# A change to a kernel

A Trainium2 kernel in Tile for eight cores. Each change is traced through the code before it is run; then its result is given, and at the end why.

## The inputs

From the reference program:

~~~python
D_MODEL = 1024
BATCH = 1
SEQ = 256
DEPTH = 2
GRID_W = 64
CTX_LEN = 256
HEAD_DIM = 128
FNET_GROUPS = 4
FNET_GROUP_DIM = 64
FNET_WIDTH = FNET_GROUPS * FNET_GROUP_DIM
GQA_Q_HEADS = 6
GQA_KV_HEADS = 2
GQA_GROUP = GQA_Q_HEADS // GQA_KV_HEADS
AB_IN_WIDTH = FNET_WIDTH + (GQA_Q_HEADS + 2 * GQA_KV_HEADS) * HEAD_DIM
AB_OUT_WIDTH = FNET_WIDTH + GQA_Q_HEADS * HEAD_DIM
ROPE_THETA = 10000.0
Q_BLOCK = 128
NA_HEADS = 8
NA_WIDTH = NA_HEADS * HEAD_DIM
NA_KH = 8
NA_KW = 16
NA_ROWS_PER_BLOCK = Q_BLOCK // GRID_W
NEG_INF = -1e30
N_EXPERTS = 64
TOP_K = 8
EXPERT_DIM = 256
SHARED_DIM = 256
ROUTE_SCALE = 2.5
MOE_BLOCK = 128
DN_ALPHA = (2 * DEPTH) ** 0.25
DN_BETA = (8 * DEPTH) ** -0.25
N_EVEN = (DEPTH + 1) // 2
N_ODD = DEPTH // 2
LN_EPS = 1e-6
RMS_EPS = 1e-6
kernel_name = "hybrid_fourier_gqa_natten_moe_deepnorm"
_drawn_inputs = setup_float32
def setup_float32(seed: int = 0) -> dict:
    key = jax.random.key(0)
    ks = iter(jax.random.split(key, 32))
    D = D_MODEL
    def nrm(shape, scale):
        return jax.random.normal(next(ks), shape, jnp.float32) * scale
    return {
        "x": nrm((BATCH, SEQ, D), 1.0),
        "c": nrm((BATCH, D), 1.0),
        "ctx": nrm((BATCH, CTX_LEN, D), 1.0),
        "c_ctx": nrm((D,), 1.0),
        "w_mod": nrm((DEPTH, D, 6 * D), 0.5 * D ** -0.5),
        "b_mod": nrm((DEPTH, 6 * D), 0.02),
        "ln1_g": 1.0 + nrm((DEPTH, D), 0.05),
        "ln1_b": nrm((DEPTH, D), 0.02),
        "ln2_g": 1.0 + nrm((DEPTH, D), 0.05),
        "ln2_b": nrm((DEPTH, D), 0.02),
        "ab_w_in": nrm((N_EVEN, D, AB_IN_WIDTH), D ** -0.5),
        "ab_w_fnet": nrm((N_EVEN, FNET_GROUPS, FNET_GROUP_DIM, FNET_GROUP_DIM), FNET_GROUP_DIM ** -0.5),
        "ab_q_norm": 1.0 + nrm((N_EVEN, HEAD_DIM), 0.05),
        "ab_k_norm": 1.0 + nrm((N_EVEN, HEAD_DIM), 0.05),
        "ab_w_out": nrm((N_EVEN, AB_OUT_WIDTH, D), AB_OUT_WIDTH ** -0.5 * DN_BETA),
        "na_w_in": nrm((N_ODD, D, 3 * NA_WIDTH), D ** -0.5),
        "na_rpb": nrm((N_ODD, NA_HEADS, 2 * NA_KH - 1, 2 * NA_KW - 1), 0.5),
        "na_w_out": nrm((N_ODD, NA_WIDTH, D), NA_WIDTH ** -0.5 * DN_BETA),
        "moe_w_router": nrm((DEPTH, D, N_EXPERTS), D ** -0.5),
        "moe_bias": nrm((DEPTH, N_EXPERTS), 0.01),
        "moe_w_gate": nrm((DEPTH, N_EXPERTS, D, EXPERT_DIM), D ** -0.5),
        "moe_w_up": nrm((DEPTH, N_EXPERTS, D, EXPERT_DIM), D ** -0.5),
        "moe_w_down": nrm((DEPTH, N_EXPERTS, EXPERT_DIM, D), EXPERT_DIM ** -0.5 * DN_BETA),
        "sh_w_gate": nrm((DEPTH, D, SHARED_DIM), D ** -0.5),
        "sh_w_up": nrm((DEPTH, D, SHARED_DIM), D ** -0.5),
        "sh_w_down": nrm((DEPTH, SHARED_DIM, D), SHARED_DIM ** -0.5 * DN_BETA),
    }
def setup_float32(seed=0):
    import zlib
    import numpy as np
    out = dict(_drawn_inputs(seed))
    spreads = {}
    factors = {'ctx': 3.64, 'ab_q_norm': 8.0, 'ab_k_norm': 8.0, 'na_rpb': 8.0}
    for name, (base, spread) in spreads.items():
        noise = np.random.default_rng([zlib.crc32(name.encode()), seed]).standard_normal(out[name].shape)
        drawn = base * np.exp(spread * noise) if base else spread * noise
        out[name] = __import__('jax').numpy.asarray(drawn.astype(out[name].dtype))
    for name, factor in factors.items():
        out[name] = (out[name] * factor).astype(out[name].dtype)
    return out
def setup_inputs():
    return {k: jnp.asarray(v).astype(jnp.bfloat16) for k, v in setup_float32(0).items()}
~~~

## The kernel

This version passes the check below. Parts that the changes do not touch are left out, as marked.

~~~python
import numpy as np
import ml_dtypes
import concourse.bass as bass
import concourse.tile as tile
from concourse import mybir
F32 = mybir.dt.float32
BF = mybir.dt.bfloat16
I32 = mybir.dt.int32
U32 = mybir.dt.uint32
AF = mybir.ActivationFunctionType
OP = mybir.AluOpType
AX = mybir.AxisListType
RG = [list(range(8))]
CHUNK = 128
ALL8 = ("core_a", "core_b", "hbm")
ALPHA = float((2 * 2) ** 0.25)
SCALE = float(128 ** -0.5)
BF_NP = ml_dtypes.bfloat16
def input_shard_spec():
    return {
        "w_mod": (None, None, ALL8),
        "b_mod": (None, ALL8),
        "moe_w_gate": (None, ALL8, None, None),
        "moe_w_up": (None, ALL8, None, None),
        "moe_w_down": (None, ALL8, None, None),
        "na_rpb": (None, ALL8, None, None),
    }
# ... lines 28 to 68 left out
    slot = np.arange(1, 129, dtype=np.float32)
# ... lines 70 to 85 left out
def kernel(tc, ins, outs):
# ... lines 87 to 90 left out
    with ExitStack() as st:
# ... lines 92 to 96 left out
        wk = phase.enter_context(tc.sbuf_pool(name="wkA", bufs=1))
        wk2 = phase.enter_context(tc.sbuf_pool(name="wkA2", bufs=2))
        psp = st.enter_context(tc.psum_pool(name="psp", bufs=6))
        psg = st.enter_context(tc.psum_pool(name="psg", bufs=1))
        def PS(name="ps"):
            return psp.tile([128, 512], F32, tag="ps", name=name)
        def PSB(name="psb"):
            return psp.tile([128, 1024], BF, tag="ps", name=name)
        def T(shape, dt, name, pool=con, **kw):
            return pool.tile(shape, dt, name=name, **kw)
        mult, add, sub = OP.mult, OP.add, OP.subtract
        V, S, G, P = nc.vector, nc.scalar, nc.gpsimd, nc.tensor
        pid = nc.sync.partition_id()
        pid = nc.sync.snap(pid)
        def after(dma, inst):
            tc.add_manual_dep(dma.ins, inst.ins.name,
                              mybir.DependencyInfo(mybir.DependencyClass.Sync, mybir.DependencyReason.DATA),
                              reason="load order")
        chain, gates, deep = [], [None], [2]
        def bulk(dst, src, gate=None):
            d = nc.sync.dma_start(dst, src)
            if gate is not None:
                gates[0] = gate
            if gates[0] is not None:
                after(d, gates[0])
            if len(chain) >= deep[0]:
                after(d, chain[-deep[0]])
            chain.append(d)
            return d
        vec = T([96, 128], BF, "vec")
        V.memset(vec[:], 0.0)
        ident = T([128, 128], BF, "ident")
# ... lines 129 to 132 left out
        GUB, DNB = 8, 8
        def gutile(shape, name):
            return wpool.tile(shape, BF, tag="gu", name=name, bufs=GUB)
# ... lines 136 to 157 left out
        zero = T([128, 1024], BF, "zero")
# ... lines 159 to 162 left out
        hdram = [nc.dram_tensor(f"hrows{l}", [8, 64 // (l + 1), 1024], BF) for l in range(2)]
        ydram = [[nc.dram_tensor(f"yrows{l}_{i}", [512 // (l + 1) + 128, 1024], BF) for i in range(2)] for l in range(2)]
        stk = [T([128, 64], BF, "stk0"), T([64, 32], BF, "stk1")]
# ... lines 166 to 174 left out
        shw = []
        nc.sync.dma_start(win[2][:, 0:4], wsrc[:, 0:4, 1024:1536])
        nc.sync.dma_start(win[2][:, 4:8], wsrc[:, 4:8, 1024:1536])
        def load_front(gate):
            nc.sync.dma_start(trig[:], tabs["trig"][bass.ds(pid * 128, 128), :].rearrange("p (c d) -> p c d", c=2))
            nc.sync.dma_start(perm[:], tabs["perm"][:, :])
            bulk(win[0][:], wsrc[:, :, 0:512], gate=gate)
            bulk(win[1][:], wsrc[:, :, 512:1024])
            nc.sync.dma_start(ft[:], tabs["ft"][bass.ds(pid * 64, 64), :].rearrange("p (c d) -> p c d", c=8))
            nc.sync.dma_start(bd[:], tabs["bd"][:, :].rearrange("p (c d) -> p c d", c=2))
            nc.sync.dma_start(wfn[:], ins["ab_w_fnet"][0].rearrange("(a g) c d -> (g c) a d", g=2))
# ... lines 186 to 204 left out
        def zero_rows(l, i, gate=None):
            for h in range(2 // (l + 1)):
                bulk(ydram[l][i][h * 256:(h + 1) * 256, :].rearrange("(a p) d -> p a d", p=128),
                     zero[:].unsqueeze(1).broadcast_to([128, 2, 1024]), gate=gate if h == 0 else None)
        def load_shared(l, gate=None):
            gu = gutile([128, 8, 2, 256], f"sgu{l}")
            bulk(gu[:, :, 0, :], ins["sh_w_gate"][l].rearrange("(k p) n -> p k n", p=128), gate=gate)
            bulk(gu[:, :, 1, :], ins["sh_w_up"][l].rearrange("(k p) n -> p k n", p=128))
            dn = wpool.tile([128, 2, 1024], BF, tag="dn", bufs=DNB, name=f"sdn{l}")
            bulk(dn[:], ins["sh_w_down"][l].rearrange("(k p) n -> p k n", p=128))
            shw.append((gu, dn))
        def load_gu(l, e, gate=None):
            gu = gutile([128, 8, 2, 256], f"gu{l}_{e}")
            bulk(gu[:, :, 0, :], ins["moe_w_gate"][l, e].rearrange("(k p) n -> p k n", p=128), gate=gate)
            bulk(gu[:, :, 1, :], ins["moe_w_up"][l, e].rearrange("(k p) n -> p k n", p=128))
            moe_w[l].append([gu, None])
        def load_dn(l, e):
            dn = wpool.tile([128, 2, 1024], BF, tag="dn", bufs=DNB, name=f"dn{l}_{e}")
            bulk(dn[:], ins["moe_w_down"][l, e].rearrange("(k p) n -> p k n", p=128))
            moe_w[l][e][1] = dn
        gtiles = [psg.tile([128, 512], F32, tag=f"g{i}", name=f"g{i}") for i in range(2)]
        ones = T([128, 128], BF, "ones")
# ... lines 227 to 238 left out
        warm = T([1, 1], BF, "warm")
# ... lines 240 to 246 left out
        def lnvec(i, l):
            o = 16 + 16 * i + 8 * l
            return vT[:, o:o + 8]
        xoT = T([128, 8, 64], F32, "xoT")
        def x_transpose():
            ps = PSB("xops")
            for k in range(8):
                P.transpose(ps[:, k * 64:(k + 1) * 64], xo[:, k * 128:(k + 1) * 128], ident[0:64, 0:64])
            V.tensor_copy(xoT[:], ps[:, 0:512].rearrange("p (k t) -> p k t", k=8))
# ... lines 256 to 270 left out
        def mod_vecs(l, al):
            mv = T([128, 6, 8, 2], F32, f"mv{l}")
            V.tensor_copy(mv[:].rearrange("p v k s -> p (v k) s"), al[:].rearrange("p r m s -> p (r m) s"))
            V.tensor_scalar(mv[:, 1], mv[:, 1], 1.0, None, add)
            return mv
        def folded(l, mv, vi, i, li, name):
            G_ = T([128, 8, 2], F32, f"G{name}")
            B_ = T([128, 8, 2], F32, f"B{name}")
            V.tensor_tensor(G_[:], mv[:, vi + 1], lnvec(i, li).unsqueeze(2).broadcast_to([128, 8, 2]), mult)
            V.tensor_tensor(B_[:], mv[:, vi + 1], lnvec(i + 1, li).unsqueeze(2).broadcast_to([128, 8, 2]), mult)
            V.tensor_tensor(B_[:], B_[:], mv[:, vi], add)
            return G_, B_
# ... lines 283 to 291 left out
        def modulate(dst, srct, mv, n_s, w):
            for s in range(n_s):
                sl = slice(s * w, (s + 1) * w)
                tmp = wrk.tile([128, 8, w], F32, tag="modtmp", name="modtmp")
                V.tensor_tensor(tmp[:], srct[:, :, sl], mv[:, 1, :, s:s + 1].broadcast_to([128, 8, w]), mult)
                V.tensor_tensor(dst[:, :, sl], tmp[:], mv[:, 0, :, s:s + 1].broadcast_to([128, 8, w]), add)
# ... lines 298 to 301 left out
        def project(ps, heads):
            for i, h in enumerate(heads):
                c0 = 256 + 128 * h
                j, o = c0 // 512, c0 % 512
                for k in range(8):
                    P.matmul(ps[:, i * 64:(i + 1) * 64], lhsT=win[j][:, k, o:o + 128], rhs=hoT[:, k, :],
                             start=(k == 0), stop=(k == 7))
        def rope(psv, nh, gain, name):
            g = T([128, 2, nh, 32], F32, f"{name}g", pool=wk)
            V.tensor_scalar(g[:].rearrange("p s h t -> p h s t"), psv.rearrange("p h (s t) -> p h s t", s=2),
                            gain, None, mult)
            rp = PS("rot")
            P.matmul(rp[:, 0:nh * 32], lhsT=perm[:], rhs=g[:, 0], start=True, stop=True)
            t1 = T([128, nh, 32], F32, f"{name}t1", pool=wk)
            V.tensor_tensor(t1[:], rp[:, 0:nh * 32].rearrange("p (h t) -> p h t", h=nh),
                            trig[:, 1:2, :].broadcast_to([128, nh, 32]), mult)
            V.tensor_tensor(g[:, 0], g[:, 0], trig[:, 0:1, :].broadcast_to([128, nh, 32]), mult)
            return g, t1
# ... lines 320 to 362 left out
        for i in range(4):
            P.matmul(psq[0:96, i:i + 1], lhsT=sqq[:, i // 2, 3 * (i % 2):3 * (i % 2) + 3, :].rearrange("p h t -> p (h t)"),
                     rhs=onec[:], start=True, stop=True)
        qg, qt1 = rope(pqv, 6, vT[:, 92:93], "q")
        qT = T([128, 2, 6, 32], BF, "qT", pool=wk)
        V.tensor_tensor(qT[:, 0], qg[:, 0], qt1[:], add)
        S.copy(qT[:, 1], qg[:, 1])
        rq = T([96, 4], F32, "rq", pool=wk)
        S.activation(rq[:], psq[0:96, 0:4], AF.Sqrt, bias=eps[0:96])
        S.activation(warm[:], rq[0:1, 0:1], AF.Exp)
        V.reciprocal(rq[:], rq[:])
        V.tensor_scalar(rq[:], rq[:], SCALE, None, mult)
# ... lines 375 to 383 left out
        for s in range(2):
            for g in range(2):
                i = 2 * s + g
                ps = PS("sc")
                n = 512 if s == 0 else 256
                kv = kall[:, :, g, :] if s == 0 else kall[:, :, g, 32:64]
                P.matmul(ps[0:96, 0:n], lhsT=qT[:, s, 3 * g:3 * g + 3, :].rearrange("p h t -> p (h t)"), rhs=kv,
                         start=True, stop=True)
                V.tensor_reduce(nmx[:, i:i + 1], ps[0:96, 0:n], axis=AX.X, op=OP.max)
                V.tensor_tensor(nmx[:, i:i + 1], nmx[:, i:i + 1], nrq[:, i:i + 1], mult)
                pb_ = T([96, 8, 64], BF, f"pb{g}", pool=wk) if s == 0 else pctx[g]
                dst = pb_[:] if s == 0 else pb_[:, :, 32:64]
                S.activation(dst, ps[0:96, 0:n].rearrange("p (r t) -> p r t", r=8), AF.Exp, bias=nmx[:, i:i + 1],
                             scale=rq[:, i:i + 1], accum_out=sums[:, i:i + 1])
                if i == 3:
                    S.activation(warm[:], sums[0:1, 3:4], AF.Sqrt)
                V.reciprocal(sums[:, i:i + 1], sums[:, i:i + 1])
                V.tensor_scalar(dst, dst, sums[:, i:i + 1], None, mult)
                pbs.append(pb_)
        for a in range(2):
            for q in range(2):
                ps = PS("fnps")
                P.matmul(ps[:, 0:64], lhsT=bd[:, q, :], rhs=wfn[:, a, :], start=True, stop=True)
                V.tensor_copy(mm[0:64, a, q, 0:64], ps[0:64, 0:64])
                S.copy(mm[64:128, a, q, 64:128], ps[64:128, 0:64])
        for cc_ in range(2):
            ps = PS("fc")
            for r in range(8):
                P.matmul(ps[:, 0:128], lhsT=vfa[:, r, 256 + cc_ * 128:256 + (cc_ + 1) * 128], rhs=ft[:, r, :],
                         start=(r == 0), stop=(r == 7))
            A = wk2.tile([128, 128], BF, tag="fA", name="fA")
            S.copy(A[:], ps[:, 0:128])
            p2 = PS("fd")
            P.matmul(p2[:, 0:64], lhsT=mm[:, cc_, 0, :], rhs=A[:, 0:64], start=True, stop=False)
            P.matmul(p2[:, 0:64], lhsT=mm[:, cc_, 1, :], rhs=A[:, 64:128], start=False, stop=True)
            S.copy(oT[:, cc_, :], p2[:, 0:64])
        ptss = []
        def p_trans(i):
            pt = PSB("pt")
            for r in range(8):
                P.transpose(pt[0:64, r * 96:(r + 1) * 96], pbs[i][:, r, :], ident[0:96, 0:96])
            pts = wk2.tile([64, 8, 96], BF, tag="pts", name="pts")
            V.tensor_copy(pts[:], pt[0:64, 0:768].rearrange("p (a q) -> p a q", a=8))
            ptss.append(pts)
        p_trans(0)
        for i in range(4):
            s, g = i // 2, i % 2
            if i < 3:
                p_trans(i + 1)
            po = PS("po")
            for r in range(8):
                P.matmul(po[:, 0:96], lhsT=vfa[:, r, g * 128:(g + 1) * 128], rhs=ptss[i][:, r, :],
                         start=(r == 0), stop=(r == 7))
            S.copy(oT[:, 2 + 3 * g:5 + 3 * g, s * 32:(s + 1) * 32], po[:, 0:96].rearrange("p (h t) -> p h t", h=3))
        def softmax_rows(sview, np_, n, scale, last):
            mx = wk2.tile([128, 1], F32, tag="mx", name="mx")[0:np_]
            V.tensor_reduce(mx[:], sview, axis=AX.X, op=OP.max)
            nm = wk2.tile([128, 1], F32, tag="nm", name="nm")[0:np_]
            V.tensor_scalar(nm[:], mx[:], -scale, None, mult)
            sm = wk2.tile([128, 1], F32, tag="sm", name="sm")[0:np_]
            pe = wk2.tile([128, n], F32, tag=f"pe{n}", name="pe")[0:np_]
            S.activation(pe[:], sview, AF.Exp, bias=nm[:], scale=scale, accum_out=sm[:])
            if last:
                S.activation(warm[:], sm[0:1, :], AF.Sqrt, scale=0.0)
            V.reciprocal(sm[:], sm[:])
            pb_ = wk2.tile([128, n], BF, tag=f"pb{n}", name="pbf")[0:np_]
            V.tensor_scalar(pb_[:], pe[:], sm[:], None, mult)
            return pb_
        def proj_out(w, oT_, nt):
            ps = PS("yps")
            pv = ps[:, 0:8 * nt].rearrange("p (k t) -> p k t", k=8)
            for dk in range(8):
                for c_ in range(8):
                    P.matmul(pv[:, dk, :], lhsT=w[:, c_, dk * 128:(dk + 1) * 128], rhs=oT_[:, c_, :],
                             start=(c_ == 0), stop=(c_ == 7))
            return pv
        def layernorm(yv, xres, mv, gi, nt, ns, nxt=None):
            w = nt // ns
            z = wrk.tile([128, 8, nt], F32, tag=f"z{nt}", name="z", bufs=1)
            for s in range(ns):
                sl = slice(s * w, (s + 1) * w)
                V.tensor_tensor(z[:, :, sl], yv[:, :, sl], mv[:, gi, :, s:s + 1].broadcast_to([128, 8, w]), mult)
            V.scalar_tensor_tensor(z[:], xres[:], ALPHA, z[:], mult, add)
            zz = wrk.tile([128, 8, 2, nt], BF, tag=f"zz{nt}", name="zz", bufs=1)
            S.activation(zz[:, :, 1, :], z[:], AF.Square)
            V.tensor_copy(zz[:, :, 0, :], z[:])
            ps = PS("lnps")
            for k in range(8):
                P.matmul(ps[:, 0:2 * nt], lhsT=ones[:], rhs=zz[:, k, :, :], start=(k == 0), stop=(k == 7))
            mean = wrk.tile([128, nt], F32, tag=f"mean{nt}", name="mean", bufs=1)
            V.tensor_copy(mean[:], ps[:, 0:nt])
            var = wrk.tile([128, nt], F32, tag=f"var{nt}", name="var", bufs=1)
            V.tensor_tensor(var[:], mean[:], mean[:], mult)
            V.scalar_tensor_tensor(var[:], ps[:, nt:2 * nt], 1e-6, var[:], add, sub)
            rstd = wrk.tile([128, nt], F32, tag=f"rstd{nt}", name="rstd", bufs=1)
            V.tensor_scalar(var[:], var[:], 1e-6, None, OP.max)
            S.activation(rstd[:], var[:], AF.Sqrt)
            if nxt is not None:
                S.activation(warm[:], rstd[0:1, 0:1], nxt)
            V.reciprocal(rstd[:], rstd[:])
            xn = wrk.tile([128, 8, nt], F32, tag=f"xn{nt}", name="xn", bufs=1)
            V.tensor_tensor(xn[:], z[:], mean[:].unsqueeze(1).broadcast_to([128, 8, nt]), sub)
            V.tensor_tensor(xn[:], xn[:], rstd[:].unsqueeze(1).broadcast_to([128, 8, nt]), mult)
            return xn
        def affine(dst, xn, g, b, nt, ns, eng=None):
            eng = eng or V
            w = nt // ns
            for s in range(ns):
                sl = slice(s * w, (s + 1) * w)
                tmp = wrk.tile([128, 8, w], F32, tag=f"aff{w}", name="aff", bufs=1)
                eng.tensor_tensor(tmp[:], xn[:, :, sl], g(s).broadcast_to([128, 8, w]), mult)
                eng.tensor_tensor(dst[:, :, sl], tmp[:], b(s).broadcast_to([128, 8, w]), add)
        def gather_tok(src, nt, name):
            al = T([128, 8, 8, nt], BF, name, pool=wk, tag="tok8")
            with tc.collective(replica_groups=RG, shared_outs=[al[:]], sems=1) as cc:
                (rv,) = cc.sems
                inc = cc.remote_dma_broadcast_einops(al[:], src[:], remote_sem=rv, repeat="R p k t -> S p R k t")
                cc.wait_inc(rv, inc, acquire=[al[:]])
            return al
        def moe(l, h2f, nt, more=None, tail_loads=None, done_hook=None, rs_hook=None):
            NT = 8 * nt
            NC = NT // 128
# ... lines 506 to 509 left out
            def shared():
                sgu = shw[l][0]
                pgs = PS("shg")
                for j in range(2):
                    for hc in range(2):
                        for k in range(8):
                            P.matmul(pgs[:, (2 * j + hc) * nt:(2 * j + hc + 1) * nt], lhsT=sgu[:, k, j, hc * 128:(hc + 1) * 128],
                                     rhs=h2[:, k, :], start=(k == 0), stop=(k == 7))
                ssl = T([128, 2 * nt], BF, f"ssl{l}", pool=wk)
                S.activation(ssl[:], pgs[:, 0:2 * nt], AF.Silu)
                sact = T([128, 2, nt], BF, f"sact{l}", pool=wk)
                V.tensor_tensor(sact[:].rearrange("p a t -> p (a t)"), ssl[:], pgs[:, 2 * nt:4 * nt], mult)
                return sact
            ps = PSB("htp")
            for k in range(8):
                P.transpose(ps[0:nt, k * 128:(k + 1) * 128], h2[:, k, :], ident[:])
            htok = T([nt, 1024], BF, f"htok{l}", pool=wk)
            S.copy(htok[:], ps[0:nt, :])
            hd = hdram[l]
            gall = T([8, 8, nt], BF, f"gall{l}")
            with tc.collective(replica_groups=RG, shared_outs=[hd[:, :, :], gall[:]], sems=2) as cc:
                inc0 = cc.remote_dma_broadcast_einops(hd[:, :, :], htok[:], remote_sem=cc.sems[0], repeat="R t d -> S R t d")
                ps = PS("rt")
                for j, hh in enumerate((h2, lo)):
                    for k in range(8):
                        P.matmul(ps[0:nt, 0:64], lhsT=hh[:, k, :], rhs=wr[l][:, k, :], start=(j == 0 and k == 0), stop=(j == 1 and k == 7))
                sc = T([nt, 64], F32, f"sc{l}")
                S.activation(sc[:], ps[0:nt, 0:64], AF.Tanh, scale=0.5)
                V.tensor_scalar(sc[:], sc[:], 0.5, 0.5, mult, add)
                se = T([nt, 64], F32, f"se{l}")
# ... lines 540 to 551 left out
                ps = PSB("gtp")
                P.transpose(ps[0:64, 0:nt], gt[:], ident[0:nt, 0:nt])
                gT = T([64, nt], BF, f"gT{l}")
                V.tensor_copy(gT[:], ps[0:64, 0:nt])
# ... lines 556 to 560 left out
            for c_ in range(NC):
                P.transpose(pg_[:, c_ * 8:(c_ + 1) * 8], gv[:, c_ * 128:(c_ + 1) * 128], ident[0:8, 0:8])
            pgv = pg_[:, 0:8 * NC].rearrange("p (a b) -> p a b", a=NC)
            mk = T([128, NC, 8], BF, f"mk{l}", pool=wk)
# ... lines 565 to 567 left out
            V.tensor_copy(rtab[:, 0:NC, :, 3], pgv)
            pp = PS("posT")
            for c_ in range(NC):
                for j in range(c_ + 1):
                    P.matmul(pp[:, c_ * 8:(c_ + 1) * 8], lhsT=(tri if j == c_ else one1)[:], rhs=mk[:, j, :],
                             start=(j == 0), stop=(j == c_))
            cps = PS("cnt")
            for c_ in range(NC):
                P.matmul(cps[:, 0:8], lhsT=one1[:], rhs=mk[:, c_, :], start=(c_ == 0), stop=(c_ == NC - 1))
# ... lines 577 to 579 left out
            def onehot(pos, behind=None):
                A = wk2.tile([128, NC, 128], BF, tag="oneh", name="oneh", bufs=3)
                for c_ in range(NC):
                    oi = V.tensor_scalar(A[:, c_, :], iota[:], pos(c_), None, OP.is_equal)
                    if behind:
                        tc.add_manual_dep(oi.ins, behind[1], NoS, reason="order")
                return A
            def slots(ohs, rhss, name, behind=None):
                n = len(ohs)
                pl = PS("pl")
                for j in range(n):
                    for c_ in range(NC):
                        pi = P.matmul(pl[:, 4 * j:4 * j + 4], lhsT=ohs[j][:, c_, :], rhs=rhss[j](c_), start=(c_ == 0), stop=(c_ == NC - 1))
                        if behind:
                            tc.add_manual_dep(pi.ins, behind[0], NoS, reason="order")
                lf = T([128, n, 4], F32, f"lf{name}", pool=wk)
                V.tensor_copy(lf[:].rearrange("p a b -> p (a b)"), pl[:, 0:4 * n])
                gi = T([128, n], U32, f"gi{name}", pool=wk)
                glist.append(V.tensor_tensor(gi[:], lf[:, :, 0], lf[:, :, 1], add))
                V.scalar_tensor_tensor(lf[:, :, 0], lf[:, :, 2], base[:, 2 * l + 1:2 * l + 2], lf[:, :, 0], mult, add)
                si = T([128, n], U32, f"si{name}", pool=wk)
                V.scalar_tensor_tensor(si[:], lf[:, :, 0], base[:, 2 * l:2 * l + 1], lf[:, :, 1], add, add)
                return [(gi[:, j:j + 1], si[:, j:j + 1], lf[:, j, 3:4]) for j in range(n)]
            xgall = T([128, 9, 1024], BF, f"xg{l}", pool=wk, tag="xg")
            def gather(gi, e):
                xg = xgall[:, e, :]
                G.indirect_dma_start(out=xg, out_offset=None, in_=hd[:, :, :].rearrange("r t d -> (r t) d"),
                                     in_offset=bass.IndirectOffsetOnAxis(gi, 0))
                return xg
            def tr(xg):
                pt = PSB("xgT")
                for k in range(8):
                    ti = P.transpose(pt[:, k * 128:(k + 1) * 128], xg[:, k * 128:(k + 1) * 128], ident[:])
                ptv = pt[:].rearrange("p (k t) -> p k t", k=8)
                xa = wk2.tile([128, 4, 128], BF, tag="xTa", name="xTa", bufs=2)
                xb = wk2.tile([128, 4, 128], BF, tag="xTb", name="xTb", bufs=2)
                S.copy(xa[:], ptv[:, 0:4])
                ci_ = V.tensor_copy(xb[:], ptv[:, 4:8])
                if not xcp:
                    xcp.extend((ti.ins.name, ci_.ins.name))
                return xa, xb
            for g_ in gtiles if l == 0 else ():
                P.matmul(g_[:], lhsT=zero[0:1, 0:128], rhs=zero[0:1, 0:512], start=True, stop=True)
            def up(x, gu, reg=None):
                sh = (lambda a: a) if reg is None else (lambda a: a.shape_from_register(reg))
                pg = gtiles[len(acts) % 2]
                for j in range(2):
                    for hc in range(2):
                        o = (2 * j + hc) * 128
                        for k in range(8):
                            P.matmul(sh(pg[:, o:o + 128]), lhsT=gu[:, k, j, hc * 128:(hc + 1) * 128], rhs=sh(x[k // 4][:, k % 4, :]),
                                     start=(k == 0), stop=(k == 7))
                sl_ = wk2.tile([128, 256], BF, tag="silu", name="silu")
                S.activation(sl_[:], pg[:, 0:256], AF.Silu)
                act = wk2.tile([128, 2, 128], BF, tag="act", name="act")
                V.tensor_tensor(act[:].rearrange("p a t -> p (a t)"), sl_[:], pg[:, 256:512], mult)
                return act
            def down(act, dn, si, ga, yd):
                ob = wk2.tile([128, 1024], BF, tag="ob", name="ob", bufs=3)
                for half in range(2):
                    po = PS("dn")
                    for hc in range(2):
                        P.matmul(po[:], lhsT=act[:, hc, :], rhs=dn[:, hc, half * 512:(half + 1) * 512], start=(hc == 0), stop=(hc == 1))
                    if half == 0:
                        S.activation(ob[:, 0:512], po[:], AF.Copy, scale=ga)
                    else:
                        obs.append(V.tensor_scalar(ob[:, 512:1024], po[:], ga, None, mult))
                return G.indirect_dma_start(out=yd[:, :], out_offset=bass.IndirectOffsetOnAxis(si, 0),
                                     in_=ob[:], in_offset=None, compute_op=add)
            def overflow():
                cnt = T([128, 8], F32, f"cnt{l}", pool=wk)
                V.tensor_copy(cnt[:], cps[:, 0:8])
                c8 = T([128, 8], F32, f"c8{l}", pool=wk)
                V.max(c8[:], cnt[:])
                flag = T([128, 1], F32, f"flag{l}", pool=wk)
                if l == 0:
                    V.scalar_tensor_tensor(flag[:], c8[:, 0:1], -float(CHUNK), c8[:, 1:2], add, OP.max)
                    V.tensor_scalar(flag[:], flag[:], CHUNK + 0.5, None, OP.is_gt)
                else:
                    V.tensor_scalar(flag[:], c8[:, 0:1], CHUNK + 0.5, None, OP.is_gt)
                cl = T([1, 9], F32, f"cl{l}", pool=wk)
                V.tensor_copy(cl[:, 0:8], cnt[0:1, :])
                V.tensor_scalar(cl[:, 8:9], c8[0:1, 0:1], -float(CHUNK), None, add)
                cli = T([1, 9], I32, f"cli{l}", pool=wk)
                V.tensor_scalar(cli[:], cl[:], 1.0, float(CHUNK), OP.max, OP.min)
                widths.append(cli)
                flagi = T([1, 1], I32, f"flagi{l}", pool=wk)
                V.tensor_copy(flagi[:], flag[0:1, :])
                if l == 0:
                    ci8 = T([128, 8], U32, f"ci8{l}", pool=wk)
                    V.max_index(ci8[:], c8[:], cnt[:])
                    ohx = T([128, 1, 8], F32, f"ohx{l}", pool=wk)
                    V.tensor_scalar(ohx[:, 0, :], cnt[:], c8[:, 0:1], None, OP.is_equal)
                    t3 = T([128, NC, 8], F32, f"t3{l}", pool=wk)
                    V.tensor_tensor(t3[:], posT[:], ohx[:].broadcast_to([128, NC, 8]), mult)
                    posx = T([128, NC], F32, f"posx{l}", pool=wk)
                    V.tensor_reduce(posx[:], t3[:], axis=AX.X, op=add)
                    posxb = T([128, NC], F32, f"posxb{l}", pool=wk)
                    V.tensor_scalar(posxb[:], posx[:], -float(CHUNK), None, add)
                    V.tensor_tensor(t3[:], rtab[:, 0:NC, :, 3], ohx[:].broadcast_to([128, NC, 8]), mult)
                    V.tensor_reduce(posx[:], t3[:], axis=AX.X, op=add)
                    nfl = T([128, 1], F32, f"nfl{l}", pool=wk)
                    V.tensor_scalar(nfl[:], flag[:], -1.0, 1.0, mult, add)
                    rtx = T([128, NC, 4], BF, f"rtx{l}", pool=wk)
                    V.tensor_copy(rtx[:], rtab[:, 0:NC, 0, :])
                    V.tensor_scalar(rtx[:, :, 3], posx[:], nfl[:], None, mult)
                    ex = nc.sync.value_load(ci8[0:1, 0:1], min_val=0, max_val=7)
                    gux = gutile([128, 8, 2, 256], "gux")
                    bulk(gux[:, :, 0, :], ins["moe_w_gate"][l, bass.ds(ex, 1)].rearrange("e (k p) n -> p (e k) n", p=128))
                    bulk(gux[:, :, 1, :], ins["moe_w_up"][l, bass.ds(ex, 1)].rearrange("e (k p) n -> p (e k) n", p=128))
                    dnx = wpool.tile([128, 2, 1024], BF, tag="dn", bufs=DNB, name="dnx")
                    bulk(dnx[:], ins["moe_w_down"][l, bass.ds(ex, 1)].rearrange("e (k p) n -> p (e k) n", p=128))
                if l == 0:
                    return flagi, posxb, rtx, gux, dnx
                return flagi, None, None, None, None
            lists, xgs, xts, acts, glist, obs, widths, scats, xcp = [], [], [], [], [], [], [], [], []
            NoS = mybir.DependencyInfo(mybir.DependencyClass.NoSync, mybir.DependencyReason.SCHED_ONLY)
            def route(es, behind=None):
                ohs = [onehot(lambda c_, e=e: posT[:, c_, e:e + 1], behind) for e in es]
                lists.extend(slots(ohs, [lambda c_, e=e: rtab[:, c_, e, :] for e in es], f"{l}_{es[0]}", behind))
                for e in es:
                    xgs.append(gather(lists[e][0], e))
            route((0,))
            route((1, 2))
            flagi, posxb, rtx, gux, dnx = overflow()
            if tail_loads is not None:
                tail_loads()
            wts = [tuple(w) for w in moe_w[l]]
            if l == 0:
                wts.append((gux, dnx))
            NX = len(wts)
            _, ns_ = nc.values_load_multi_w_load_instructions(
                widths[0][0:1, 0:NX], engines=[mybir.EngineType.PE], min_val=1, max_val=CHUNK,
                skip_runtime_bounds_check_because="clamped to [1, CHUNK] where the widths are computed")
            regs = [nc.tensor.shape_register(e) for e in range(NX)]
            for e in range(0, NX, 4):
                nc.tensor.move_shape(regs[e:e + 4], [[(1, n)] for n in ns_[e:e + 4]])
            route((3, 4))
            xts.append(tr(xgs[0]))
            xts.append(tr(xgs[1]))
            acts.append(up(xts[0], wts[0][0], regs[0]))
            route((5, 6, 7), xcp)
            if l == 0:
                A = onehot(lambda c_: posxb[:, c_:c_ + 1], xcp)
                lists += slots([A], [lambda c_: rtx[:, c_, :]], f"{l}_x", xcp)
                xgs.append(gather(lists[8][0], 8))
            def step(e):
                if e + 2 < NX:
                    xts.append(tr(xgs[e + 2]))
                if e + 1 < NX:
                    acts.append(up(xts[e + 1], wts[e + 1][0], regs[e + 1]))
                if True:
                    scats[:] = [down(acts[e], wts[e][1], lists[e][1], lists[e][2], yds[e % 2])]
            for e in range(NX - 1):
                step(e)
            order = (1, 0) if l == 0 else (0, 1)
            rs = T([128, 8, 1024], BF, f"rs{l}", pool=wpool, tag="wout")[0:2 * nt]
            incs = {}
            def send(cc, i):
                incs[i] = cc.remote_dma_broadcast_einops(rs[i * nt:(i + 1) * nt], yds[i][0:NT, :], remote_sem=cc.sems[i],
                                                         rearrange="R (S t) d -> S t R d", sizes={"t": nt})
            with tc.collective(replica_groups=RG, shared_outs=[rs[:]], sems=2) as cc:
                step(NX - 1)
                if done_hook is not None:
                    done_hook(obs[-1])
                sact = shared()
                fl = nc.values_load(flagi[:], min_val=0, max_val=1)
                with tc.If(fl > 0):
                    with tc.For_i(0, 8) as ei:
                        guf, dnf = wts[0]
                        for j, nm in enumerate(("moe_w_gate", "moe_w_up")):
                            nc.sync.dma_start(guf[:, :, j, :], ins[nm][l, bass.ds(ei, 1)].rearrange("e (k p) n -> p (e k) n", p=128))
                        nc.sync.dma_start(dnf[:], ins["moe_w_down"][l, bass.ds(ei, 1)].rearrange("e (k p) n -> p (e k) n", p=128))
                        for ch in range(1, NT // CHUNK):
                            pf = wk2.tile([128, NC, 1], F32, tag="pf", name="pf", bufs=1)
                            V.tensor_scalar(pf[:], posT[:, :, bass.ds(ei, 1)], -float(CHUNK * ch), None, add)
                            rf = wk2.tile([128, NC, 4], BF, tag="rf", name="rf", bufs=1)
                            V.tensor_copy(rf[:], rtab[:, 0:NC, bass.ds(ei, 1), :].rearrange("p a b c -> p (a b) c"))
                            ((gi, si, ga),) = slots([onehot(lambda c_: pf[:, c_, :])], [lambda c_: rf[:, c_, :]], f"{l}_f{ch}")
                            down(up(tr(gather(gi, 0)), guf), dnf, si, ga, yds[order[1]])
                n0 = len(nc.cur_bb.bb.instructions)
                for i in order:
                    send(cc, i)
                for ins_ in nc.cur_bb.bb.instructions[n0:]:
                    tc.add_manual_dep(ins_, scats[-1].ins.name,
                                      mybir.DependencyInfo(mybir.DependencyClass.NoSync, mybir.DependencyReason.SCHED_ONLY),
                                      reason="send order")
                for i in order:
                    cc.wait_inc(cc.sems[i], incs[i], acquire=[rs[i * nt:(i + 1) * nt]])
            S.activation(warm[:], sact[0:1, 0, 0:1], AF.Sqrt, scale=0.0)
            if rs_hook is not None:
                rseen = T([1, 1], BF, f"rseen{l}")
                rs_hook(V.tensor_copy(rseen[:], rs[0:1, 0, 0:1]))
            ps = PS("rsum")
            for dk in range(8):
                o = ps[:, dk * nt:(dk + 1) * nt]
                for hc in range(2):
                    P.matmul(o, lhsT=shw[l][1][:, hc, dk * 128:(dk + 1) * 128], rhs=sact[:, hc, :], start=(hc == 0), stop=False)
                for r in range(8):
                    P.matmul(o, lhsT=rs[:, r, dk * 128:(dk + 1) * 128], rhs=stk[l][:], start=False, stop=(r == 7))
            return ps[:, 0:8 * nt].rearrange("p (k t) -> p k t", k=8)
        psr = PS("flipps")
        P.matmul(psr[:], lhsT=flip[:], rhs=raw[:].rearrange("p a b c -> p (a b c)"), start=True, stop=True)
        rawf = psr[:].rearrange("p (a b c) -> p a b c", a=2, b=4)
        for qc in range(2):
            bt = wk2.tile([128, 4, 64], F32, tag="bt", name="bt")
            V.tensor_tensor(bt[:], rawf[:, qc], msk[:, 0:1, :].broadcast_to([128, 4, 64]), mult)
            V.tensor_tensor(bt[:], bt[:], msk[:, 1:2, :].broadcast_to([128, 4, 64]), add)
            V.tensor_copy(bias[:, qc, :, 0, :], bt[:].rearrange("p a (b c) -> p (a b) c", c=32))
        yv = proj_out(wout, oT, 64)
        mv, G2, B2 = mv0, G2_0, B2_0
        xn = layernorm(yv, xoT, mv, 2, 64, 2, AF.Silu)
        h2 = T([128, 8, 64], F32, "h2f_0")
        affine(h2, xn, lambda s: G2[:, :, s:s + 1], lambda s: B2[:, :, s:s + 1], 64, 2)
        x1 = T([128, 8, 64], F32, "x1_0")
        affine(x1, xn, lambda s: lnvec(0, 0).unsqueeze(2), lambda s: lnvec(1, 0).unsqueeze(2), 64, 1, eng=G)
        phase.close()
        wk = phase.enter_context(tc.sbuf_pool(name="wkB", bufs=1))
# ... lines 798 to 800 left out
        def load_e(l, e, gate=None):
            load_gu(l, e, gate=gate)
            load_dn(l, e)
# ... lines 804 to 807 left out
        def load_mod1(hh):
            for h2_ in range(2):
                bulk(wmod[1][hh][:, h2_ * 4:h2_ * 4 + 4, :], src1[:, h2_ * 4:h2_ * 4 + 4, hh * 384:(hh + 1) * 384])
        def loads_routed(gate):
            for e in range(5, 8):
                load_e(0, e, gate if e == 5 else None)
                if e == 5:
                    zero_rows(0, 1)
        def loads_tail():
            load_shared(0)
        def loads_rs(gate):
# ... lines 819 to 821 left out
            load_mod1(1)
            wna.append(gutile([128, 8, 3, 128], "wna"))
            for j in range(3):
                bulk(wna[0][:, :, j, :], ins["na_w_in"][0].rearrange("(k p) n -> p k n", p=128)[:, :, bass.ds(pid * 128 + j * 1024, 128)])
# ... lines 826 to 828 left out
            wout2.append(wpool.tile([128, 8, 1024], BF, tag="wout", name="wout2"))
            for q in range(4):
                bulk(wout2[0][:, 2 * q:2 * q + 2], wo2[:, 2 * q:2 * q + 2])
        ff = moe(0, h2, 64, loads_routed, loads_tail, rs_hook=loads_rs)
        def mod_layer1():
            mine1, _ = mod_mine(1)
            al1 = T([128, 8, 6, 2], F32, "modall1")
            with tc.collective(replica_groups=RG, shared_outs=[al1[:]], sems=1) as cc:
                (rv,) = cc.sems
                inc = cc.remote_dma_broadcast_einops(al1[:], mine1[:], remote_sem=rv, repeat="R p m s -> S p R m s")
                cc.wait_inc(rv, inc, acquire=[al1[:]])
            mv1 = mod_vecs(1, al1)
            V.tensor_scalar(mv1[:, 4], mv1[:, 4], 1.0, None, add)
            G2_1, B2_1 = folded(1, mv1, 3, 0, 1, "2_1")
            G3, B3 = folded(1, mv1, 0, 2, 0, "3")
            return mv1, G2_1, B2_1, G3, B3
        mv1, G2_1, B2_1, G3, B3 = mod_layer1()
        xn = layernorm(ff, x1, mv, 5, 64, 2, AF.Exp)
        hl = T([128, 8, 64], BF, "hl")
        affine(hl, xn, lambda s: G3[:, :, s:s + 1], lambda s: B3[:, :, s:s + 1], 64, 2)
        x2l = T([128, 8, 32], F32, "x2l")
        affine(x2l, xn[:, :, 0:32], lambda s: lnvec(2, 0).unsqueeze(2), lambda s: lnvec(3, 0).unsqueeze(2), 32, 1)
        wna = wna[0]
        mv, G2, B2 = mv1, G2_1, B2_1
        phase.close()
        wk = phase.enter_context(tc.sbuf_pool(name="wkC", bufs=1))
        wk2 = phase.enter_context(tc.sbuf_pool(name="wkC2", bufs=2))
# ... lines 856 to 858 left out
        for e in range(2, 8):
            load_e(1, e, hsync if e == 2 else None)
            if e == 4:
                zero_rows(1, 0)
                zero_rows(1, 1)
        load_shared(1)
        psq, psk = PS("nq"), PS("nk")
        for k in range(8):
            P.matmul(psq[:, 0:256], lhsT=wna[:, k, 0, :], rhs=ha[:, :, k, 0:32], start=(k == 0), stop=(k == 7))
        for k in range(8):
            P.matmul(psk[:], lhsT=wna[:, k, 1, :], rhs=ha[:, :, k, :], start=(k == 0), stop=(k == 7))
        nq = T([128, 256], BF, "nqs", pool=wk)
        nk_ = T([128, 512], BF, "nks", pool=wk)
        S.copy(nq[:], psq[:, 0:256])
        V.tensor_copy(nk_[:], psk[:])
        nv = T([128, 4, 128], BF, "nvs", pool=wk)
        psv = PS("nv")
        for k in range(8):
            P.matmul(psv[:], lhsT=wna[:, k, 2, :], rhs=ha[:, :, k, :], start=(k == 0), stop=(k == 7))
        nvT = T([128, 512], BF, "nvT", pool=wk)
        S.copy(nvT[:], psv[:])
        ps = PSB("nvp")
        for c_ in range(4):
            P.transpose(ps[:, c_ * 128:(c_ + 1) * 128], nvT[:, c_ * 128:(c_ + 1) * 128], ident[:])
        V.tensor_copy(nv[:], ps[:, 0:512].rearrange("p (a b) -> p a b", a=4))
        npT = T([128, 4, 2, 128], BF, "npT", pool=wk)
        for qc in range(2):
            ps = PS("nsc")
            P.matmul(ps[:], lhsT=nq[:, qc * 128:(qc + 1) * 128], rhs=nk_[:], start=True, stop=True)
            sb = wk2.tile([128, 512], F32, tag="nsb", name="nsb")
            V.scalar_tensor_tensor(sb[:], ps[:], SCALE, bias[:, qc].rearrange("p r s t -> p (r s t)"), mult, add)
            pb_ = softmax_rows(sb[:], 128, 512, 1.0, qc == 1)
            pt = PSB("npt")
            for i in range(4):
                P.transpose(pt[:, i * 128:(i + 1) * 128], pb_[:, i * 128:(i + 1) * 128], ident[:])
            V.tensor_copy(npT[:, :, qc, :], pt[:, 0:512].rearrange("p (a q) -> p a q", a=4))
        pso = PS("no")
        for i in range(4):
            P.matmul(pso[:, 0:256], lhsT=nv[:, i, :], rhs=npT[:, i, :, :], start=(i == 0), stop=(i == 3))
        no = T([128, 256], BF, "nosb", pool=wk)
        V.tensor_copy(no[:], pso[:, 0:256])
        oT1 = T([128, 8, 32], BF, "oT1")
        with tc.collective(replica_groups=RG, shared_outs=[oT1[:]], sems=1) as cc:
            (rv,) = cc.sems
            inc = cc.remote_dma_broadcast_einops(oT1[:], no[:], remote_sem=rv, rearrange="R p (S t) -> S p R t")
            cc.wait_inc(rv, inc, acquire=[oT1[:]])
        yv = proj_out(wout2[0], oT1, 32)
        xn = layernorm(yv, x2l, mv, 2, 32, 1, AF.Silu)
        h2 = T([128, 8, 32], F32, "h2f_1")
        affine(h2, xn, lambda s: G2[:, :, s:s + 1], lambda s: B2[:, :, s:s + 1], 32, 1)
        x3 = T([128, 8, 32], F32, "x3")
        affine(x3, xn, lambda s: lnvec(0, 1).unsqueeze(2), lambda s: lnvec(1, 1).unsqueeze(2), 32, 1, eng=G)
        phase.close()
        wk = phase.enter_context(tc.sbuf_pool(name="wkD", bufs=1))
        wk2 = phase.enter_context(tc.sbuf_pool(name="wkD2", bufs=2))
        ff = moe(1, h2, 32)
        xn = layernorm(ff, x3, mv, 5, 32, 1)
        xf = T([128, 8, 32], BF, "xf")
        affine(xf, xn, lambda s: lnvec(2, 1).unsqueeze(2), lambda s: lnvec(3, 1).unsqueeze(2), 32, 1)
        ps = PSB("fin")
        for k in range(8):
            P.transpose(ps[0:32, k * 128:(k + 1) * 128], xf[:, k, :], ident[:])
        xr = T([32, 1024], BF, "xr")
        V.tensor_copy(xr[:], ps[0:32, :])
        fin = T([32, 8, 1024], BF, "fin", pool=wpool, tag="wout")
        with tc.collective(replica_groups=RG, shared_outs=[fin[:]], sems=1) as cc:
            (rv,) = cc.sems
            inc = cc.remote_dma_broadcast_einops(fin[:], xr[:], remote_sem=rv, repeat="R p d -> S p R d")
            cc.wait_inc(rv, inc, acquire=[fin[:]])
        nc.sync.dma_start(out[0].rearrange("(r p) d -> p r d", r=8), fin[:])
~~~

## The check

Each version is built for the chip and then run in the instruction-level simulator with its race detector on. The run must end, and the outputs must be finite and agree with the reference within bounds. A version can fail by a data race, a semaphore race, a deadlock, NaN or inf, wrong values, a read of memory that it has not written, or a refusal by the build. The simulator fills memory that was never written with NaN and refuses most reads of bytes that still belong to an earlier tile. Tile gives a tile its slot at its first write; tiles of one tag take their slots in the order in which the code first writes them, while other ready work may be reordered; a deadlock over slots is found when the kernel is built. The race detector takes semaphore waits and drains, with what follows from them, as order. Queue order serves between TensorE's matmuls and transposes, except in the row-tile case below; on another engine it does not order a compute instruction's write after an earlier compute instruction's read, whatever the distance. It also counts as data races, when nothing orders them, two engines on one PSUM bank and 32-partition quadrant, reads included; two matmuls from different row tiles of one tiling mode into one bank and quadrant; and two Pool instructions in which different Q7 cores both read or both write the same 16 partitions, the cores being counted from each operand's start partition. A wait on an engine's compute instruction covers its earlier compute instructions. Most reads of SBUF or PSUM bytes last written under another tensor's name are refused, padding included.

## Change 1, to the kernel above

~~~diff
--- before.py
+++ after.py
@@ -449,6 +449,13 @@
             pb_ = wk2.tile([128, n], BF, tag=f"pb{n}", name="pbf")[0:np_]
             V.tensor_scalar(pb_[:], pe[:], sm[:], None, mult)
             return pb_
+        NoS = mybir.DependencyInfo(mybir.DependencyClass.NoSync, mybir.DependencyReason.SCHED_ONLY)
+        def keep_warm(n, behind):
+            ps = PS("warmps")
+            for _ in range(n):
+                m = P.matmul(ps[:], lhsT=ident[:], rhs=zero[:, 0:512], start=True, stop=True)
+                tc.add_manual_dep(m.ins, behind.ins.name, NoS, reason="order")
+            return m
         def proj_out(w, oT_, nt):
             ps = PS("yps")
             pv = ps[:, 0:8 * nt].rearrange("p (k t) -> p k t", k=8)
@@ -457,7 +464,7 @@
                     P.matmul(pv[:, dk, :], lhsT=w[:, c_, dk * 128:(dk + 1) * 128], rhs=oT_[:, c_, :],
                              start=(c_ == 0), stop=(c_ == 7))
             return pv
-        def layernorm(yv, xres, mv, gi, nt, ns, nxt=None):
+        def layernorm(yv, xres, mv, gi, nt, ns, nxt=None, wait=0):
             w = nt // ns
             z = wrk.tile([128, 8, nt], F32, tag=f"z{nt}", name="z", bufs=1)
             for s in range(ns):
@@ -469,7 +476,9 @@
             V.tensor_copy(zz[:, :, 0, :], z[:])
             ps = PS("lnps")
             for k in range(8):
-                P.matmul(ps[:, 0:2 * nt], lhsT=ones[:], rhs=zz[:, k, :, :], start=(k == 0), stop=(k == 7))
+                lnmm = P.matmul(ps[:, 0:2 * nt], lhsT=ones[:], rhs=zz[:, k, :, :], start=(k == 0), stop=(k == 7))
+            if wait:
+                keep_warm(wait, lnmm)
             mean = wrk.tile([128, nt], F32, tag=f"mean{nt}", name="mean", bufs=1)
             V.tensor_copy(mean[:], ps[:, 0:nt])
             var = wrk.tile([128, nt], F32, tag=f"var{nt}", name="var", bufs=1)
@@ -599,6 +608,7 @@
                 V.scalar_tensor_tensor(lf[:, :, 0], lf[:, :, 2], base[:, 2 * l + 1:2 * l + 2], lf[:, :, 0], mult, add)
                 si = T([128, n], U32, f"si{name}", pool=wk)
                 V.scalar_tensor_tensor(si[:], lf[:, :, 0], base[:, 2 * l:2 * l + 1], lf[:, :, 1], add, add)
+                plast.append(pi)
                 return [(gi[:, j:j + 1], si[:, j:j + 1], lf[:, j, 3:4]) for j in range(n)]
             xgall = T([128, 9, 1024], BF, f"xg{l}", pool=wk, tag="xg")
             def gather(gi, e):
@@ -692,15 +702,18 @@
                 if l == 0:
                     return flagi, posxb, rtx, gux, dnx
                 return flagi, None, None, None, None
-            lists, xgs, xts, acts, glist, obs, widths, scats, xcp = [], [], [], [], [], [], [], [], []
-            NoS = mybir.DependencyInfo(mybir.DependencyClass.NoSync, mybir.DependencyReason.SCHED_ONLY)
+            lists, xgs, xts, acts, glist, obs, widths, scats, xcp, plast = [], [], [], [], [], [], [], [], [], []
             def route(es, behind=None):
                 ohs = [onehot(lambda c_, e=e: posT[:, c_, e:e + 1], behind) for e in es]
                 lists.extend(slots(ohs, [lambda c_, e=e: rtab[:, c_, e, :] for e in es], f"{l}_{es[0]}", behind))
                 for e in es:
                     xgs.append(gather(lists[e][0], e))
             route((0,))
+            if l == 1:
+                keep_warm(2, plast[-1])
             route((1, 2))
+            if l == 1:
+                keep_warm(2, plast[-1])
             flagi, posxb, rtx, gux, dnx = overflow()
             if tail_loads is not None:
                 tail_loads()
@@ -715,6 +728,8 @@
             for e in range(0, NX, 4):
                 nc.tensor.move_shape(regs[e:e + 4], [[(1, n)] for n in ns_[e:e + 4]])
             route((3, 4))
+            if l == 1:
+                keep_warm(8, plast[-1])
             xts.append(tr(xgs[0]))
             xts.append(tr(xgs[1]))
             acts.append(up(xts[0], wts[0][0], regs[0]))
@@ -757,6 +772,12 @@
                             V.tensor_copy(rf[:], rtab[:, 0:NC, bass.ds(ei, 1), :].rearrange("p a b c -> p (a b) c"))
                             ((gi, si, ga),) = slots([onehot(lambda c_: pf[:, c_, :])], [lambda c_: rf[:, c_, :]], f"{l}_f{ch}")
                             down(up(tr(gather(gi, 0)), guf), dnf, si, ga, yds[order[1]])
+                ps = PS("rsum")
+                P.matmul(ps[:, 0:8 * nt], lhsT=zero[0:1, 0:128], rhs=zero[0:1, 0:8 * nt], start=True, stop=False)
+                for dk in range(8):
+                    for hc in range(2):
+                        sm_ = P.matmul(ps[:, dk * nt:(dk + 1) * nt], lhsT=shw[l][1][:, hc, dk * 128:(dk + 1) * 128],
+                                       rhs=sact[:, hc, :], start=False, stop=False)
                 n0 = len(nc.cur_bb.bb.instructions)
                 for i in order:
                     send(cc, i)
@@ -766,17 +787,15 @@
                                       reason="send order")
                 for i in order:
                     cc.wait_inc(cc.sems[i], incs[i], acquire=[rs[i * nt:(i + 1) * nt]])
-            S.activation(warm[:], sact[0:1, 0, 0:1], AF.Sqrt, scale=0.0)
+            S.activation(warm[:], rs[0:1, 0, 0:1], AF.Sqrt, scale=0.0)
+            keep_warm(30 if l == 0 else 24, sm_)
             if rs_hook is not None:
                 rseen = T([1, 1], BF, f"rseen{l}")
                 rs_hook(V.tensor_copy(rseen[:], rs[0:1, 0, 0:1]))
-            ps = PS("rsum")
             for dk in range(8):
                 o = ps[:, dk * nt:(dk + 1) * nt]
-                for hc in range(2):
-                    P.matmul(o, lhsT=shw[l][1][:, hc, dk * 128:(dk + 1) * 128], rhs=sact[:, hc, :], start=(hc == 0), stop=False)
                 for r in range(8):
-                    P.matmul(o, lhsT=rs[:, r, dk * 128:(dk + 1) * 128], rhs=stk[l][:], start=False, stop=(r == 7))
+                    P.matmul(o, lhsT=rs[:, r, dk * 128:(dk + 1) * 128], rhs=stk[l][:], start=False, stop=(dk == 7 and r == 7))
             return ps[:, 0:8 * nt].rearrange("p (k t) -> p k t", k=8)
         psr = PS("flipps")
         P.matmul(psr[:], lhsT=flip[:], rhs=raw[:].rearrange("p a b c -> p (a b c)"), start=True, stop=True)
@@ -843,7 +862,7 @@
             G3, B3 = folded(1, mv1, 0, 2, 0, "3")
             return mv1, G2_1, B2_1, G3, B3
         mv1, G2_1, B2_1, G3, B3 = mod_layer1()
-        xn = layernorm(ff, x1, mv, 5, 64, 2, AF.Exp)
+        xn = layernorm(ff, x1, mv, 5, 64, 2, AF.Exp, 26)
         hl = T([128, 8, 64], BF, "hl")
         affine(hl, xn, lambda s: G3[:, :, s:s + 1], lambda s: B3[:, :, s:s + 1], 64, 2)
         x2l = T([128, 8, 32], F32, "x2l")
@@ -871,6 +890,12 @@
         nk_ = T([128, 512], BF, "nks", pool=wk)
         S.copy(nq[:], psq[:, 0:256])
         V.tensor_copy(nk_[:], psk[:])
+        npT = T([128, 4, 2, 128], BF, "npT", pool=wk)
+        nsc = []
+        for qc in range(2):
+            ps = PS("nsc")
+            P.matmul(ps[:], lhsT=nq[:, qc * 128:(qc + 1) * 128], rhs=nk_[:], start=True, stop=True)
+            nsc.append(ps)
         nv = T([128, 4, 128], BF, "nvs", pool=wk)
         psv = PS("nv")
         for k in range(8):
@@ -881,10 +906,8 @@
         for c_ in range(4):
             P.transpose(ps[:, c_ * 128:(c_ + 1) * 128], nvT[:, c_ * 128:(c_ + 1) * 128], ident[:])
         V.tensor_copy(nv[:], ps[:, 0:512].rearrange("p (a b) -> p a b", a=4))
-        npT = T([128, 4, 2, 128], BF, "npT", pool=wk)
         for qc in range(2):
-            ps = PS("nsc")
-            P.matmul(ps[:], lhsT=nq[:, qc * 128:(qc + 1) * 128], rhs=nk_[:], start=True, stop=True)
+            ps = nsc[qc]
             sb = wk2.tile([128, 512], F32, tag="nsb", name="nsb")
             V.scalar_tensor_tensor(sb[:], ps[:], SCALE, bias[:, qc].rearrange("p r s t -> p (r s t)"), mult, add)
             pb_ = softmax_rows(sb[:], 128, 512, 1.0, qc == 1)
@@ -919,7 +942,8 @@
         for k in range(8):
             P.transpose(ps[0:32, k * 128:(k + 1) * 128], xf[:, k, :], ident[:])
         xr = T([32, 1024], BF, "xr")
-        V.tensor_copy(xr[:], ps[0:32, :])
+        V.tensor_copy(xr[:, 0:512], ps[0:32, 0:512])
+        S.copy(xr[:, 512:1024], ps[0:32, 512:1024])
         fin = T([32, 8, 1024], BF, "fin", pool=wpool, tag="wout")
         with tc.collective(replica_groups=RG, shared_outs=[fin[:]], sems=1) as cc:
             (rv,) = cc.sems
~~~

### Trace

1. Hunks in order.
   - `NoS` moves out to kernel scope. `keep_warm` takes a tile of tag `ps` (6 slots, one 2 KiB bank each) and writes it n times from `ident` and `zero`.
   - `layernorm` gains `wait`, binds `lnmm` and may call `keep_warm`.
   - `slots` appends `pi` to a new list `plast`.
   - Layer 1 of `moe` calls `keep_warm` with 2, 2 and 8.
   - `rsum` is opened inside the collective by a zero matmul, and the shared-expert matmuls move before the sends.
   - The `warm` Sqrt reads `rs` instead of `sact`; `keep_warm(30 or 24, sm_)` follows; the late loop keeps only the `rs` matmuls, with one stop.
   - The layer 0 final layernorm passes `wait=26`.
   - Both `nsc` score matmuls move ahead of the value projection.
   - The copy into `xr` is split between VectorE and ScalarE.

2. `keep_warm` operands: `lhsT=ident[:]` is [128,128] bf16 and `rhs=zero[:, 0:512]` is [128,512] bf16, both in SBUF. The output is 512 fp32, 2048 bytes, exactly one bank. Is `zero` filled before this? Its fill falls in left-out lines. The passing code already reads all 128 partitions and 1024 columns of it in `zero_rows`, and row 0 in the `gtiles` matmuls, so those bytes are written under that name. `ident` feeds full transposes such as the `htp` one. Every matmul has `start=True`, so no old accumulator value is added.

3. Names and order edges. `tc.add_manual_dep(m.ins, behind.ins.name, NoS, ...)` has the same argument order as `tc.add_manual_dep(pi.ins, behind[0], NoS, ...)`. The predecessor is always an earlier TensorE instruction: `lnmm`, `plast[-1]` or `sm_`. `plast` is created on the line before `route` is defined, and `slots` is first called from `route((0,))`. `pi` is bound because the loops over `n` and `NC` make at least one trip: NC is 4 at layer 0 and 2 at layer 1. `ps` inside `keep_warm` is local, so the `ps` of `moe` still means `rsum` afterwards. The edges point backward in the code only, so they form no cycle.

4. Can the unread `warmps` tiles block slots? A tile's release depends on its accessors, here only its matmuls. At layer 1, after `route((0,))`, earlier tiles still possibly held include `cps`, which `overflow` reads through `V.tensor_copy(cnt[:], cps[:, 0:8])`. The `pl` tile of route 0 frees after its `lf` copy, and `warmps` frees after two matmuls. The `pl` of `route((1, 2))` follows, then another `warmps`, then `cps` is read. Only `cps` outlives the neighbours, so at least one of six slots always comes free without needing a later tile. After `route((3, 4))`, eight matmuls pass before `tr`; nothing they need lies behind them. In `layernorm` the live tiles are `yv` and `lnps`, with `warmps` as a third, which closes the slot question there.

5. Repeated writes to one bank by 30 matmuls: all are K=128, M=128 and stay in TensorE order. The Trainium skill's TensorE page says matmuls start and complete in program order. No other engine touches `warmps`, so no bank conflict arises on that tile. The next user of the slot is a TensorE write, again in that queue.

6. The `rsum` group. At layer 0, nt=64: the opening matmul writes 128 partitions by 512 columns with zeros; at layer 1, 256 columns. The output is `lhsT` [1,128] transposed times [1,8*nt], so the shapes agree. Does one start suffice for eight interleaved groups? The Trainium skill's PSUM page says a first matmul clears the bits of the whole bank on the quadrants written and sets them for its outputs; later matmuls without it add where the bit is set. All 128 partitions and all columns read later are covered.
   - First trip: dk=0, hc=0 adds to columns 0..63 on top of 0. Middle trip: dk=4, hc=1 adds to 256..319. Last: dk=7, hc=1 adds to 448..511.
   - The later `rs` matmuls use `start=False` throughout, and add eight terms per dk. The sum equals the earlier one: two shared terms plus eight received terms.
   - In the earlier form each dk restarted the bank after the previous group was done. Here a restart would break the open groups, but none remains.
   - `stop` is set only at dk=7, r=7. The PSUM page gives the last flag no observable effect on hardware, so on a chip columns 0..447 would read correctly in `layernorm`.

7. Row tiles: the opening matmul contracts over 1 row, the shared ones over 128, and those on `rs` over 128 (layer 0) or 64 (layer 1), all starting at partition 0. Is that the forbidden pair? The check names different row tiles of one tiling mode; here tiles at row 0 of different heights overlap in the array. `gtiles` already receives K=1 followed by K=128 in one bank.

8. Inputs of the moved shared matmuls: `sact` comes from `shared()` before the `tc.If`, and `shw[l][1]` from `load_shared`, called in `loads_tail` (layer 0) or ahead of attention (layer 1). Both precede in code; Tile adds the waits. `n0` is taken after these matmuls, so the send edges still reach only send instructions. None of these matmuls needs received data, so the sends are not held by a wait that depends on them. `rsum` is first written after the loop body's tiles, and stays live through `layernorm`, one slot. `warmps` and any tiles of the partly omitted `mod_mine` use the other five, as before.

9. `S.activation(warm[:], rs[0:1, 0, 0:1], AF.Sqrt, scale=0.0)`: who writes that element? `rs[0:nt]` arrives through index 0 of `send`, and `cc.wait_inc(..., acquire=[rs[i * nt:(i + 1) * nt]])` for i=0 covers it on both `order` values. The existing `rseen` copy reads the same element at layer 0. The rows are finite expert sums, so 0 times it gives a zero and the root is zero. `rs` shares tag `wout`; one more early reader only adds to the release of that slot, and that reader depends on nothing loaded later.

10. Attention: order of first writes is `psq`, `psk`, `nsc` 0, `nsc` 1, `psv`, `nvp`: exactly six. The seventh, `npt`, needs a free slot, and `psq` is released by `S.copy(nq[:], psq[:, 0:256])`, which waits only on the q matmuls. `psk` follows likewise. `npt` for qc=0 needs `pb_`, made from `nsc` 0; no read waits on a later tile. `nq` and `nk_` are traced above the moved matmuls. `npT` has its own slot and its first write stays in the loop.

11. The `xr` split: do ScalarE and VectorE read one bank and quadrant at once? The `fin` tile is [128,1024] bf16, one bank, and both copies read partitions 0..31, so unsynchronised they would collide. Both are accesses to one PSUM tensor, where Tile serializes two engines on a same bank. The `tr` helper splits in the same form, `S.copy(xa[:], ptv[:, 0:4])` and `V.tensor_copy(xb[:], ptv[:, 4:8])`, on one tile. All 1024 columns of `xr` are written (0..511 and 512..1023), and the broadcast reads `xr[:]`, so it depends on both.

12. Weighing: no place leads to a failure. The riskiest new access is the open `rsum` accumulation across eight column groups; the line with `start=True, stop=False` over `ps[:, 0:8 * nt]` closes it by setting all bits on zeros. Second is the two-engine read of `fin`, closed by the serialization of same-bank accesses. The forecast is that the version passes, with a small remainder for slot order near the omitted lines.

Verdict before the run: it passes the check (chance of passing: 88 in 100).

### Result

The version passed the check.

## Why change 1 passed

A near version deadlocked:

~~~text
concourse.bass_interp.DeadlockException: Deadlock detected!
Tile pl_1736 (needed by I-1711, BassTileConditionalBlock from kernel.py::767) is waiting for a slot of tag 'ps' of pool 'psp' (bufs=6); only 1 of that tag's slots is held (by rsum_1680), but this control-flow block can't start until as many are free as its body uses.
If the tiles on a line above must be live at the same time, raise bufs= for their tag or give some of them another tag.
Core 0, ins I-1983, InstRemoteDMABroadcastHostgenTriggerAnt from kernel.py::754 deadlocked waiting for instruction I-1811, InstDMACopy from kernel.py::657 to complete in instruction I-1983
[cut]
~~~

From that version to this one:

~~~diff
--- before.py
+++ after.py
@@ -759,9 +759,4 @@
                     done_hook(obs[-1])
                 sact = shared()
-                ps = PS("rsum")
-                for dk in range(8):
-                    for hc in range(2):
-                        sm_ = P.matmul(ps[:, dk * nt:(dk + 1) * nt], lhsT=shw[l][1][:, hc, dk * 128:(dk + 1) * 128],
-                                       rhs=sact[:, hc, :], start=(dk == 0 and hc == 0), stop=False)
                 fl = nc.values_load(flagi[:], min_val=0, max_val=1)
                 with tc.If(fl > 0):
@@ -778,4 +773,10 @@
                             ((gi, si, ga),) = slots([onehot(lambda c_: pf[:, c_, :])], [lambda c_: rf[:, c_, :]], f"{l}_f{ch}")
                             down(up(tr(gather(gi, 0)), guf), dnf, si, ga, yds[order[1]])
+                ps = PS("rsum")
+                P.matmul(ps[:, 0:8 * nt], lhsT=zero[0:1, 0:128], rhs=zero[0:1, 0:8 * nt], start=True, stop=False)
+                for dk in range(8):
+                    for hc in range(2):
+                        sm_ = P.matmul(ps[:, dk * nt:(dk + 1) * nt], lhsT=shw[l][1][:, hc, dk * 128:(dk + 1) * 128],
+                                       rhs=sact[:, hc, :], start=False, stop=False)
                 n0 = len(nc.cur_bb.bb.instructions)
                 for i in order:
@@ -795,5 +796,5 @@
                 o = ps[:, dk * nt:(dk + 1) * nt]
                 for r in range(8):
-                    P.matmul(o, lhsT=rs[:, r, dk * 128:(dk + 1) * 128], rhs=stk[l][:], start=False, stop=(r == 7))
+                    P.matmul(o, lhsT=rs[:, r, dk * 128:(dk + 1) * 128], rhs=stk[l][:], start=False, stop=(dk == 7 and r == 7))
             return ps[:, 0:8 * nt].rearrange("p (k t) -> p k t", k=8)
         psr = PS("flipps")
~~~

The place most easily broken is where `ps = PS("rsum")` is first written. `rsum` stays live past the collective, through the matmuls on `rs` and the `layernorm` that reads it. The `tc.If(fl > 0)` body takes `ps` tiles itself: `pl` in `slots`, `xgT` in `tr`, `dn` in `down`.

In the near version the shared-expert matmuls into `rsum` stood before `fl = nc.values_load(...)`, so `rsum` held a slot when the block was reached. Its message says so: `pl_1736`, needed by the conditional block, waits for tag `ps`; only one slot is held, by `rsum_1680`, "but this control-flow block can't start until as many are free as its body uses". `rsum` could not be released, because its last matmuls read `rs`, which comes from sends placed after the block. The message also shows a send trigger waiting for a DMA.

Here the first write of `rsum` follows `down(up(tr(gather(gi, 0)), guf), dnf, si, ga, yds[order[1]])`, so the block takes its slots first. The deciding rule, all of a block's slots free before it starts, comes from the message.

The sums hold too: `start=True, stop=False` over `ps[:, 0:8 * nt]` sets every bit on zeros, and each later matmul adds. That the near version would also have summed right is not run.

On a chip. No chip run of this version is shown, and a pass in the simulator leaves that open.

The trace in hindsight. The forecast was right. Step 8 decided it, saying `rsum` is "first written after the loop body's tiles", but took it as an ordinary slot count; the rule that a control-flow block needs all its slots free at the start was missing.

The sums of step 6 hold, though its word "restarted" is loose: in the earlier form `start=(hc == 0)` on the first shared matmul of each dk cleared the has-written bits of the whole bank, not its data, and it did so only after the previous dk's group was complete, so the finished sums stayed in place.

Step 2 leaned on left-out lines for the fill of `zero`, and step 8 on `mod_mine`, whose body is left out. The pass settles the slot doubts of steps 4, 8 and 10 for the build, and step 11's split read for the checker.

To carry over. When a long-lived PSUM tile is moved earlier near a Tile conditional or loop, check whether its first write comes before the block and its release depends on work after it, since, as the message puts it, the block can't start until as many of that tag's slots are free as its body uses.
